# A change to a kernel

A Trainium2 kernel in raw Bass. Each change is traced through the code before it is run; then its result is given, and at the end why.

## The inputs

From the reference program:

~~~python
D_MODEL = 1024
BATCH = 1
SEQ = 256
DEPTH = 2
CHUNK = 64
WINDOW = 128
WIN_CHUNKS = WINDOW // CHUNK
WIN_KEYS = WIN_CHUNKS * CHUNK
ATTN_WIDTH = D_MODEL // 2
POOL_WIDTH = D_MODEL - ATTN_WIDTH
HEAD_DIM = 64
N_Q_HEADS = ATTN_WIDTH // HEAD_DIM
N_KV_HEADS = 2
Q_PER_KV = N_Q_HEADS // N_KV_HEADS
KV_WIDTH = N_KV_HEADS * HEAD_DIM
POOL_WINDOWS = (2, 4, 8, 16)
N_POOL_GROUPS = len(POOL_WINDOWS)
POOL_GROUP_WIDTH = POOL_WIDTH // N_POOL_GROUPS
IN_WIDTH = ATTN_WIDTH + 2 * KV_WIDTH + POOL_WIDTH
D_FF = 2816
N_EXPERTS = 8
TOP_K = 2
N_DENSE = (DEPTH + 1) // 2
N_MOE = DEPTH // 2
RMS_EPS = 1e-6
kernel_name = "hybrid_swa_sink_pool_moe_sandwich"
_drawn_inputs = setup_inputs
def setup_inputs(seed: int = 0) -> dict:
    key = jax.random.key(seed)
    ks = jax.random.split(key, 20)
    f = jnp.float32
    def nrm(k, shape, fan_in):
        return jax.random.normal(k, shape, f) * (fan_in ** -0.5)
    def gain(k, shape):
        return 1.0 + 0.1 * jax.random.normal(k, shape, f)
    return {
        "x": jax.random.normal(ks[0], (BATCH, SEQ, D_MODEL), f),
        "pre_mix_gain": gain(ks[1], (DEPTH, D_MODEL)),
        "w_in": nrm(ks[2], (DEPTH, D_MODEL, IN_WIDTH), D_MODEL),
        "attn_sinks": jax.random.normal(ks[3], (DEPTH, N_Q_HEADS), f),
        "pool_w": nrm(ks[4], (DEPTH, N_POOL_GROUPS, POOL_GROUP_WIDTH, POOL_GROUP_WIDTH), POOL_GROUP_WIDTH),
        "pool_scale": gain(ks[5], (DEPTH, POOL_WIDTH)),
        "attn_out_gain": gain(ks[6], (DEPTH, ATTN_WIDTH)),
        "pool_out_gain": gain(ks[7], (DEPTH, POOL_WIDTH)),
        "w_out": nrm(ks[8], (DEPTH, D_MODEL, D_MODEL), D_MODEL),
        "post_mix_gain": gain(ks[9], (DEPTH, D_MODEL)),
        "pre_ffn_gain": gain(ks[10], (DEPTH, D_MODEL)),
        "post_ffn_gain": gain(ks[11], (DEPTH, D_MODEL)),
        "dense_w_gate": nrm(ks[12], (N_DENSE, D_MODEL, D_FF), D_MODEL),
        "dense_w_up": nrm(ks[13], (N_DENSE, D_MODEL, D_FF), D_MODEL),
        "dense_w_down": nrm(ks[14], (N_DENSE, D_FF, D_MODEL), D_FF),
        "moe_router": nrm(ks[15], (N_MOE, D_MODEL, N_EXPERTS), D_MODEL),
        "moe_w_gate": nrm(ks[16], (N_MOE, N_EXPERTS, D_MODEL, D_FF), D_MODEL),
        "moe_w_up": nrm(ks[17], (N_MOE, N_EXPERTS, D_MODEL, D_FF), D_MODEL),
        "moe_w_down": nrm(ks[18], (N_MOE, N_EXPERTS, D_FF, D_MODEL), D_FF),
    }
def setup_inputs(seed=0):
    import zlib
    import numpy as np
    out = dict(_drawn_inputs(seed))
    spreads = {}
    factors = {}
    for name, (base, spread) in spreads.items():
        noise = np.random.default_rng([zlib.crc32(name.encode()), seed]).standard_normal(out[name].shape)
        drawn = base * np.exp(spread * noise) if base else spread * noise
        out[name] = __import__('jax').numpy.asarray(drawn.astype(out[name].dtype))
    for name, factor in factors.items():
        out[name] = (out[name] * factor).astype(out[name].dtype)
    return out
~~~

## The kernel

This version passes the check below. Parts that the changes do not touch are left out, as marked.

~~~python
from contextlib import ExitStack
import concourse.bass as bass
from concourse import mybir
F32 = mybir.dt.float32
F32R = mybir.dt.float32r
I32 = mybir.dt.int32
ACT = mybir.ActivationFunctionType
ALU = mybir.AluOpType
AX = mybir.AxisListType
P = 128
EPS = 1e-6
CHUNK = 64
HEAD_DIM = 64
N_HEADS = 8
POOL_WINDOWS = (2, 4, 8, 16)
PAD = 16
FAR = 2.0 ** 100
NOT_CHOSEN = -4096.0
PRE_MIX, POOL, ATTN, POST_MIX, PRE_FFN, POST_FFN = range(6)
T_MIX, T_OUT, T_FFN = range(3)
B_GU, B_TP, B_MISC, B_Y = 0, 2, 3, 4
B_HT, B_XG = 6, 7
B_LOGITS, B_PLACES, B_COUNTS, B_ALL, B_XG0 = 4, 4, 7, ((0, 1), (5, 6)), (3, 7)
B_XT = {T_MIX: (2, 4), T_OUT: (4, 6), T_FFN: (4, 6)}
B_KV, B_U, B_Q, B_KT, B_POOLED, B_POOL_OUT = (0, 2), (1, 0), (3, 7), 6, (1, 0), 1
B_WARM, B_GAIN_COLS, B_SCALES = 0, 7, 5
B_SCORES, B_ATTN, B_OUT = (4, 6), (4, 2), (0, 2)
AW = HEAD_DIM + 1
def build_trunk(nc, x, pre_mix_gain, w_in, attn_sinks, pool_w, pool_scale, attn_out_gain, pool_out_gain, w_out,
                post_mix_gain, pre_ffn_gain, post_ffn_gain, dense_w_gate, dense_w_up, dense_w_down, moe_router,
                moe_w_gate, moe_w_up, moe_w_down, out):
    _, S, D = x.shape
    DEPTH = w_in.shape[0]
    E, _, F = moe_w_gate.shape[1:]
    KT = D // P
    TT = S // P
    FC = 256
    NCH = F // FC
    HALF = D // 2
    NG = len(POOL_WINDOWS)
# ... lines 41 to 63 left out
    PIECES = 2 * NCH
    WIDE = 2 * FC
# ... lines 66 to 93 left out
    with ExitStack() as ctx:
        def sb(name, shape, dt=F32, at=ctx):
            return at.enter_context(nc.sbuf_tensor(name, shape, dt))
        def sem(name):
            return ctx.enter_context(nc.semaphore(name))
        lead = sb("lead", [P, 96])
        raw_gu = sb("raw_gu", [P, 2, KT, 2 * FC])
        raw_d = sb("raw_d", [P, 2, 2, D])
        hi_gu = sb("hi_gu", [P, 2, KT, 2 * FC], F32R)
        lo_gu = sb("lo_gu", [P, 2, KT, 2 * FC], F32R)
# ... lines 104 to 118 left out
        ident = sb("ident", [P, P])
        ident_r = sb("ident_r", [P, P], F32R)
# ... lines 121 to 125 left out
        recip_count = sb("recip_count", [P, NG, PAD])
# ... lines 127 to 135 left out
        bias = sb("bias", [P, TT, N_HEADS, P], F32R, at=mix)
        means0 = sb("means0", [P, NG, P], at=mix)
        means1 = sb("means1", [P, NG, P], at=mix)
# ... lines 139 to 142 left out
        u_rows = sb("u_rows", [P, TT, HALF], at=mix)
        pooled_t = sb("pooled_t", [P, TT, NG, P], at=mix)
# ... lines 145 to 151 left out
        means_prev = sb("means_prev", [P, NG, PAD], at=mix)
        v_rows = sb("v_rows", [P, TT, 2, AW], at=mix)
        v_mid = sb("v_mid", [P, 2, AW], at=mix)
        row_max = sb("row_max", [P, TT, N_HEADS], at=mix)
        top = sb("top", [P, TT, N_HEADS], at=mix)
        neg_top = sb("neg_top", [P, TT, N_HEADS], at=mix)
        sink_gap = sb("sink_gap", [P, TT, N_HEADS], at=mix)
        sink_exp = sb("sink_exp", [P, TT, N_HEADS], at=mix)
        denom_all = sb("denom_all", [P, TT, N_HEADS], at=mix)
        inv_denom = sb("inv_denom", [P, TT, N_HEADS], at=mix)
# ... lines 162 to 167 stand in the diff
            return ps[:, B_SCORES[t] + s // 4, (s % 4) * P:(s % 4 + 1) * P]
        def in_order(keys, t):
# ... lines 170 to 173 left out
        silu = sb("silu", [P, 2, FC])
# ... lines 175 to 202 left out
        before = sb("before", [P, P], F32R)
# ... lines 204 to 214 left out
        slot = sb("slot", [P, 2, TT, E + 1])
# ... lines 216 to 238 left out
        ps = ctx.enter_context(nc.psum_tensor("ps", [P, 8, 512], F32))
# ... lines 240 to 257 left out
        gu_loaded = [[sem(f"gu_loaded{b}_{h}") for h in range(2)] for b in range(2)]
# ... lines 259 to 263 left out
        gu_hi_done = sem("gu_hi_done")
        gu_lo_done = sem("gu_lo_done")
        gu_used = sem("gu_used")
        d_hi_done = sem("d_hi_done")
        d_lo_done = sem("d_lo_done")
        d_used = sem("d_used")
# ... lines 270 to 275 stand in the diff
        root_done = sem("root_done")
        rstd_done = sem("rstd_done")
# ... lines 278 to 285 left out
        u_mm = sem("u_mm")
        q_mm = sem("q_mm")
        k_turned = sem("k_turned")
        kv_copied = sem("kv_copied")
# ... lines 290 to 292 left out
        pooled_mm = sem("pooled_mm")
        pooled_copied = sem("pooled_copied")
# ... lines 295 to 365 left out
        scattered = sem("scattered")
# ... lines 367 to 374 stand in the diff
            gain_plan += [(2, l, POST_FFN)] if l == 0 else [(1, l, PRE_FFN), (0, l, POST_FFN)]
        def gain_of(l, n):
            at = next(i for i, g in enumerate(gain_plan) if g[1:] == (l, n))
# ... lines 378 to 380 left out
        def gain_level(s, fill):
# ... lines 382 to 392 left out
        def piece(parity, h, columns=None):
            if columns is None:
                return (slice(None), parity, slice(h * KT // 2, (h + 1) * KT // 2))
            return (slice(None), parity, slice(None), slice(columns, columns + FC))
# ... lines 397 to 402 stand in the diff
            if m < M_U1A:
                return slot, h, (slice(None), slot, slice(None), slice(h * FC, (h + 1) * FC))
            if m < M_OUT0A:
                return slot, h, (slice(None), slot, slice(h * KT // 2, (h + 1) * KT // 2), slice(0, FC))
            return slot, h, (slice(None), slot, slice(h * KT // 2, (h + 1) * KT // 2))
        def mix_count(l, m):
            return 2 * use_mix(l, 0) + m + 1
        block = ctx.enter_context(nc.Block())
        @block.sync
        def _(sp):
            def free_piece(use, h):
                if not (isinstance(use, int) and use < 2):
                    sp.wait_ge(gu_lo_done, use * 2 + (h - 3))
            W_IN_COLUMNS = {M_KV: HALF, M_U0: HALF + 2 * P, M_Q0: 0, M_Q1: FC, M_U1A: HALF + 4 * P, M_U1B: HALF + 4 * P}
            def load_mix(l, m):
                slot, h, _ = mix_piece(l, m)
                base = 2 * use_mix(l, 0)
# ... lines 420 to 429 left out
                if free > 0:
                    sp.wait_ge(gu_lo_done, free)
                k0, kn = (0, KT) if m < M_U1A else (h * KT // 2, KT // 2)
                if m < M_U1A:
                    to, c0, n = slice(h * FC, (h + 1) * FC), W_IN_COLUMNS[m], FC
                elif m < M_OUT0A:
                    to, c0, n = slice(0, FC), W_IN_COLUMNS[m], FC
                else:
                    to, c0, n = slice(0, WIDE), (m - M_OUT0A) // 2 * WIDE, WIDE
# ... lines 439 to 558 left out
        def _(pool):
            def load_gain(n):
                s, l, what = gain_plan[n]
                fill = gain_of(l, what)[1]
                if fill:
                    _, lf, former = [g for g in gain_plan[:n] if g[0] == s][-1]
# ... lines 565 to 575 left out
                    g = {POST_MIX: post_mix_gain, PRE_FFN: pre_ffn_gain, POST_FFN: post_ffn_gain}[what]
                    pool.dma_start(gains[s][:], wide(g)).then_inc(gain_loaded[s], 16)
# ... lines 578 to 583 stand in the diff
                for s in range(N_HEADS):
# ... lines 585 to 593 stand in the diff
                pool.wait_ge(masks_made, MASKS_FILLED)
                for g, w in enumerate(POOL_WINDOWS):
                    pool.affine_select(out=band[:, g, :], in_=band[:, g, :], compare_op=ALU.is_gt, fill=0.0, base=w,
                                       pattern=[[-1, P]], channel_multiplier=1).then_inc(masks_made, 1)
                    pool.affine_select(out=means_prev[:, g, :], in_=means_prev[:, g, :], compare_op=ALU.is_gt, fill=0.0,
# ... lines 599 to 604 stand in the diff
                pool.tensor_copy(v_mid[0:CHUNK, :, 0:HEAD_DIM], v_rows[0:CHUNK, 1, :, 0:HEAD_DIM]).then_inc(v_mid_ready, 1)
                pool.wait_ge(v_mid_ready, 2 * l + 1)
                pool.tensor_copy(v_mid[CHUNK:P, :, 0:HEAD_DIM], v_rows[CHUNK:P, 0, :, 0:HEAD_DIM]).then_inc(v_mid_ready, 1)
            pool.memset(ident[:], 0.0).then_inc(const_made, 1)
            pool.memset(eps[:], EPS).then_inc(const_made, 1)
            pool.wait_ge(const_made, 2)
            pool.affine_select(out=ident[:], in_=ident[:], compare_op=ALU.not_equal, fill=1.0, base=0,
                               pattern=[[-1, P]], channel_multiplier=1).then_inc(const_made, 1)
# ... lines 613 to 618 stand in the diff
            pool.wait_ge(gu_hi_done, 3)
            for n in (0, 1):
# ... lines 621 to 635 left out
            pool.iota(slot_iota[:], pattern=[[1, P]], base=0, channel_multiplier=0,
                      allow_small_or_imprecise_dtypes=True).then_inc(ffn_const_made, 1)
# ... lines 638 to 640 left out
            pool.iota(tok_iota[:], pattern=[[P, TT], [0, 2]], base=0, channel_multiplier=1,
                      allow_small_or_imprecise_dtypes=True).then_inc(ffn_const_made, 1)
            pool.iota(dest0[:], pattern=[[0, TT], [P, E - 1]], base=1, channel_multiplier=0,
                      allow_small_or_imprecise_dtypes=True).then_inc(ffn_const_made, 1)
            pool.wait_ge(ffn_const_made, 6)
            pool.affine_select(out=before0[:], in_=before0[:], compare_op=ALU.is_gt, fill=0.0, base=0,
                               pattern=[[1, P]], channel_multiplier=-1).then_inc(ffn_const_made, 1)
            pool.affine_select(out=tie[:], in_=tie[:], compare_op=ALU.is_gt, fill=0.0, base=0,
                               pattern=[[1, E], [-1, E]], channel_multiplier=0).then_inc(ffn_const_made, 1)
# ... lines 650 to 678 left out
        def _(act):
# ... lines 680 to 699 left out
            def split_mix(l, m):
                slot, h, at = mix_piece(l, m)
                act.wait_ge(gu_loaded[slot][h], 32 * (use_mix(l, m // 2) // 2 + 1))
                if m in (M_Q0, M_Q1) and l:
                    act.wait_ge(d_used, NCH)
                elif m in (M_U1A, M_U1B):
                    act.wait_ge(kv_mm, TT * (l + 1))
                elif m in (M_OUT0A, M_OUT0B):
                    act.wait_ge(q_mm, 2 * (l + 1))
                elif m in (M_OUT1A, M_OUT1B):
                    act.wait_ge(u_mm, 2 * TT * (l + 1))
                act.copy(hi_gu[at], raw_gu[at]).then_inc(gu_hi_done, 1)
            def split_first(l, j):
# ... lines 713 to 719 left out
                act.copy(hi_gu[at], raw_gu[at]).then_inc(gu_hi_done, 1)
            def norm(idx, src, junk_out, n):
# ... lines 722 to 724 left out
                act.activation(root[:, at], sum_sq[:, at], ACT.Sqrt, scale=1.0 / n,
                               bias=eps[:, 0:1]).then_inc(root_done, 1)
            def norm_by_halves(l, n, t, b, junk_rows=junk_squares, ready=lambda h: None):
# ... lines 728 to 736 left out
                act.activation(sum_sq[:, at], second, ACT.Identity, scale=1.0 / D, bias=eps[:, 0:1]).then_inc(sq_done, 1)
                act.wait_ge(sq_done, idx + 1)
                act.activation(root[:, at], first, ACT.Sqrt, scale=1.0 / D, bias=sum_sq[:, at]).then_inc(root_done, 1)
# ... lines 740 to 756 left out
            def copy_kv(l, t):
                act.wait_ge(kv_mm, TT * l + t + 1)
                r = scale_of(norm_id(l, PRE_MIX, t))
                act.activation(k_rows[:, t, :, :, :], ps[:, B_KV[t], 0:P].rearrange("p (g a d) -> p g a d", g=2, a=1)
                               .broadcast_to([P, 2, 2, HEAD_DIM]), ACT.Copy, scale=r).then_inc(kv_copied, 1)
                act.activation(v_rows[:, t, :, 0:HEAD_DIM], ps[:, B_KV[t], P:2 * P].rearrange("p (g d) -> p g d", g=2),
# ... lines 763 to 774 stand in the diff
                for s in range(N_HEADS):
                    act.activation(probs[t][:, s, :], scores_at(t, s), ACT.Exp,
                                   bias=neg_top[:, t, s:s + 1], scale=HEAD_DIM ** -0.5).then_inc(exp_done, 1)
                act.wait_ge(gap_ready, TT * l + t + 1)
                act.activation(sink_exp[:, t, :], sink_gap[:, t, :], ACT.Exp).then_inc(sink_exp_done, 1)
# ... lines 780 to 783 left out
            def head_norm(l, n, t):
# ... lines 785 to 788 left out
                c0 = HALF if n == POOL else 0
# ... lines 790 to 811 left out
            def mixing(l):
# ... lines 813 to 842 left out
                act.copy(scale_rows[:], ps[:, B_SCALES, 0:S]).then_inc(scales_copied, 1)
                if l == 0:
                    act.copy(gain_cols[:, 2 * KT:3 * KT], ps[:, B_SCALES, S:S + KT]).then_inc(gain_cols_ready, 1)
                act.wait_ge(k_turned, l + 1)
                act.copy(k_t[:], ps[:, B_KT, :].rearrange("p (g s) -> p g s", g=2)).then_inc(k_copied, 1)
                split_mix(l, M_OUT0A)
# ... lines 849 to 864 stand in the diff
                split_mix(l, M_OUT1B)
# ... lines 866 to 882 left out
                act.copy(router[:, :, 0, :], router_raw[:]).then_inc(router_hi_done, 1)
# ... lines 884 to 899 left out
            def network():
                def split_d(c, m):
# ... lines 902 to 905 left out
                    for k in range(2):
                        act.copy(hi_d[:, k, :], raw_d[:, c % 2, k, :]).then_inc(d_hi_done, 1)
                def turn(chunk, to=ht_hi):
                    act.wait_ge(h_turned, chunk + 1)
                    act.copy(to[:], ps[:, B_TP, :].rearrange("p (k s) -> p k s", k=2)).then_inc(ht_hi_done, 1)
# ... lines 911 to 1100 left out
        def _(pe):
# ... lines 1102 to 1138 left out
            def spread_scales(l):
                if l == 0:
                    pe.wait_ge(ffn_rows_loaded, 16)
                    pe.transpose(ps[:, B_SCALES, S:S + KT], gain_rows[0:KT, 1, :], ident[0:KT, 0:KT])
                pe.wait_ge(rstd_done, norm_id(l, PRE_MIX, TT - 1) + 1)
                for t in range(TT):
# ... lines 1145 to 1153 stand in the diff
                return last
            def cols_times(slot, c0, o):
                for k in range(KT):
                    last = mm3(o, hi_gu[:, slot, k, c0:c0 + P], lo_gu[:, slot, k, c0:c0 + P], xt_hi[:, k, :],
                               xt_lo[:, k, :], k == 0, k == KT - 1)
                return last
            def weights_ready(l, m, k):
                if l == 0 and m in (M_KV, M_U0) and k < KT // 2:
                    pe.wait_ge(first_lo, m + 1)
                else:
                    pe.wait_ge(gu_lo_done, mix_count(l, m))
            def kv(l, t, between=None):
                def ready(k):
                    if between and k == KT // 2:
                        between()
                    raw_ready(l, T_MIX, t, k)
# ... lines 1170 to 1183 stand in the diff
                    last = cols_times(use_mix(l, 1) % 2, n * FC + m * P, ps[:, B_Q[n], m * S:(m + 1) * S])
                last.then_inc(q_mm, 1)
            def turn_keys(l):
                pe.wait_ge(kv_copied, 2 * TT * (l + 1))
                for g in range(2):
                    for t in range(TT):
                        last = pe.transpose(in_order(ps[:, B_KT, g * S:(g + 1) * S], t),
# ... lines 1191 to 1196 left out
            def score_products(l, t):
                for m in range(4):
                    for r in range(2):
# ... lines 1200 to 1205 left out
                        for c, own in enumerate((keys[:, CHUNK:3 * CHUNK], in_order(keys, 1))):
                            at = slice(c * CHUNK, (c + 1) * CHUNK)
                            last = pe.matmul(scores_at(t, 4 * r + m)[at], q_t[rows64, m, P + c * CHUNK:P + (c + 1) * CHUNK],
                                             own, start=False, stop=True, skip_group_check=True)
                last.then_inc(scores_mm, 1)
            def turn_probs(l, t):
                pe.wait_ge(exp_done, N_HEADS * (TT * l + t + 1))
                for s in range(N_HEADS):
                    last = pe.transpose(scores_at(t, s), probs[t][:, s, :], ident[:])
                last.then_inc(probs_turned, 1)
            def attend(l, t):
                pe.wait_ge(probs_copied_a, TT * l + t + 1)
                pe.wait_ge(probs_copied_v, TT * l + t + 1)
                if t:
# ... lines 1220 to 1240 stand in the diff
                pe.wait_ge(pool_w_loaded, 16 * (l + 1))
                if t:
                    pe.wait_ge(pool_scaled, TT * l + 1)
                for g in range(NG):
                    last = pe.matmul(ps[:, B_POOL_OUT, g * P:(g + 1) * P], pooled_t[:, t, g, :], pool_w_sb[:, g, :],
                                     start=True, stop=True)
                last.then_inc(pool_mm, 1)
            def out_products(l, t, n, after):
                slot = use_mix(l, W_IN_USES + n) % 2
                a = slice(t * P, (t + 1) * P)
                for k in range(KT):
                    if t == 0 and k % (KT // 2) == 0:
                        pe.wait_ge(gu_lo_done, mix_count(l, M_OUT0A + 2 * n + k // (KT // 2)))
# ... lines 1254 to 1264 left out
            def mixing(l):
                if l == 0:
                    pe.wait_ge(zeros_warm, 1)
                    warm(4)
                    turn_raw(l, T_MIX, 0, turn_gains)
                    warm(4)
# ... lines 1271 to 1276 stand in the diff
                    kv(l, 1)
                q(l, 0)
                spread_scales(l)
                turn_keys(l)
# ... lines 1281 to 1287 stand in the diff
                score_biases(0)
# ... lines 1289 to 1305 stand in the diff
                out_products(l, 0, 1, {0: lambda: turn_rows(l, T_OUT, 1)})
# ... lines 1307 to 1341 left out
            def all_piece(j, t, between=None):
                hi, lo = flat_piece(hi_gu, piece_slot(0, j)), flat_piece(lo_gu, piece_slot(0, j))
                a = slice(t * P, (t + 1) * P)
                pe.wait_ge(gu_lo_done, piece_of(0, 0, j) + (PIECE0 + 1))
# ... lines 1346 to 1642 left out
            pe.wait_ge(const_made, 4)
# ... lines 1644 to 1654 left out
        def _(dve):
            steps = [0]
            def link(ins):
                steps[0] += 1
                ins.then_inc(vec_step, 1)
                dve.wait_ge(vec_step, steps[0])
            def split_gu(use, parity, h, columns=None):
                dve.wait_ge(gu_hi_done, use * 2 + (h + 1))
                at = piece(parity, h, columns)
                dve.tensor_tensor(lo_gu[at], raw_gu[at], hi_gu[at].bitcast(F32), ALU.subtract
                                  ).then_inc(gu_lo_done, 1)
            def split_mix(l, m):
                dve.wait_ge(gu_hi_done, mix_count(l, m))
# ... lines 1668 to 1673 stand in the diff
                if half == 0:
                    dve.wait_ge(first_hi, m + 1)
                else:
                    dve.wait_ge(gu_hi_done, mix_count(0, m))
                dve.tensor_tensor(lo_gu[at], raw_gu[at], hi_gu[at].bitcast(F32), ALU.subtract
                                  ).then_inc(first_lo if half == 0 else gu_lo_done, 1)
# ... lines 1680 to 1698 left out
            def scale_of(idx):
                at = norm_column(idx)
                dve.wait_ge(root_done, idx + 1)
                dve.reciprocal(rstd[:, at], root[:, at]).then_inc(rstd_done, 1)
# ... lines 1703 to 1710 left out
            def pre_norm(l, n, t):
                s, fill = gain_of(l, n)
                r = scale_of(norm_id(l, n, t))
                dve.wait_ge(gain_loaded[s], gain_level(s, fill))
                dve.scalar_tensor_tensor(rows[:, t, :], x_res[:, t, :], r, gains[s][:], ALU.mult, ALU.mult
                                         ).then_inc(rows_ready, 1)
            def weighted_halves(l, n, t, b, to=rows):
                s, fill = gain_of(l, n)
                dve.wait_ge(gain_loaded[s], gain_level(s, fill))
                for h in range(2):
# ... lines 1721 to 1723 left out
                    dve.tensor_tensor(to[:, t, cols], ps[:, b + h, :], gains[s][:, cols], ALU.mult).then_inc(vec_step, 1)
# ... lines 1725 to 1735 left out
            def post_norm(l, n, t, src):
                s, fill = gain_of(l, n)
                r = scale_of(norm_id(l, n, t))
# ... lines 1739 to 1762 stand in the diff
                link(dve.tensor_reduce(row_max[:, t, :], banks(B_SCORES[t], 2).rearrange("p (s k) -> p s k", k=P), AX.X,
                                       ALU.max))
                sink = sinks[:, l, :].rearrange("p (m r) -> p r m", r=2)
                by = lambda x: x[:, t, :].rearrange("p (r m) -> p r m", r=2)
                link(dve.scalar_tensor_tensor(by(top), by(row_max), HEAD_DIM ** -0.5, sink, ALU.mult, ALU.max))
                dve.tensor_scalar(neg_top[:, t, :], top[:, t, :], -1.0, None, ALU.mult).then_inc(top_ready, 1)
                dve.tensor_tensor(by(sink_gap), sink, by(top), ALU.subtract).then_inc(gap_ready, 1)
# ... lines 1770 to 1773 left out
            def attention_out(l, t):
                dve.wait_ge(attn_mm, TT * l + t + 1)
                dve.wait_ge(sink_exp_done, TT * l + t + 1)
                mixed = ps[:, B_ATTN[t]:B_ATTN[t] + 2, 0:4 * AW].rearrange("p r (m c) -> p r m c", c=AW)
                by = lambda x: x[:, t, :].rearrange("p (r m) -> p r m", r=2)
                link(dve.tensor_tensor(by(denom_all), mixed[:, :, :, HEAD_DIM], by(sink_exp), ALU.add))
                link(dve.reciprocal(inv_denom[:, t, :], denom_all[:, t, :]))
                dve.tensor_tensor(rows[:, t, 0:HALF].rearrange("p (m r d) -> p m r d", r=2, d=HEAD_DIM),
# ... lines 1782 to 1787 stand in the diff
                dve.wait_ge(pool_mm, TT * l + t + 1)
                dve.tensor_tensor(rows[:, t, HALF:D], ps[:, B_POOL_OUT, :], gains[s][:, 0:HALF], ALU.mult
                                  ).then_inc(pool_scaled, 1)
            def head_norm(l, n, t):
                s, fill = gain_of(l, ATTN)
                dve.wait_ge(gain_loaded[s], gain_level(s, fill))
                c0 = HALF if n == POOL else 0
# ... lines 1795 to 1801 left out
            def mixing(l):
                if l == 0:
# ... lines 1804 to 1811 left out
                    split_mix(l, M_Q0)
# ... lines 1813 to 1819 stand in the diff
                    raw_low(l, T_MIX, 0, 1)
                    post_halves(0, POST_FFN, 1, B_Y + 2)
                    split_mix(l, M_Q0)
# ... lines 1823 to 1826 left out
                    split_mix(l, M_Q1)
                split_mix(l, M_U1A)
                split_mix(l, M_U1B)
                copy_q(l, 0)
# ... lines 1831 to 1847 stand in the diff
                split_mix(l, M_OUT1B)
# ... lines 1849 to 1876 left out
            def first_hidden(idx):
                _, t, place = FIRST_HIDDEN[idx]
                dve.wait_ge(silu_done, idx + 1)
                dve.scalar_tensor_tensor(hidden[:, place, :], ps[:, FIRST_BANKS[idx], FC:2 * FC], ffn_scale(t),
                                         silu[:, place, :], ALU.mult, ALU.mult).then_inc(h_done, 1)
            def ffn_scale(t):
                return rstd[:, norm_column(norm_id(0, PRE_FFN, t))]
            def network():
                def split_d(c, chunk, between=None):
                    for k in range(2):
# ... lines 1887 to 1892 left out
                        dve.tensor_tensor(lo, raw_d[:, c % 2, k, :], hi.bitcast(F32), ALU.subtract).then_inc(d_lo_done, 1)
# ... lines 1894 to 2070 left out
            def experts():
# ... lines 2072 to 2106 left out
                for n in range(2):
                    ks = slice(n * 4, (n + 1) * 4)
                    dve.wait_ge(last_hi_done, n + 1)
                    dve.scalar_tensor_tensor(half_of(xt_lo, 0)[:, ks, :], ps[:, B_Y + n, :].rearrange("p (k s) -> p k s", k=4),
                                             slot_gate[:, 0:1], half_of(xt_hi, 0)[:, ks, :].bitcast(F32), ALU.mult,
                                             ALU.subtract).then_inc(last_lo_done, 1)
# ... lines 2113 to 2118 left out
            def finish(t):
                s, fill = gain_of(1, POST_FFN)
                dve.tensor_tensor(rows[:, t, :], acc[:, t, :], gains[s][:], ALU.mult).then_inc(gained, 1)
# ... lines 2122 to 2124 left out
            def overflow_experts():
# ... lines 2126 to 2129 left out
                with dve.Fori(0, E // 2) as i:
                    for q in (E, E + 1):
# ... lines 2132 to 2137 left out
                        dve.tensor_tensor(half_of(xt_lo, q % 2), banks(B_HT, 2).rearrange("p (k s) -> p k s", k=KT),
                                          half_of(xt_hi, q % 2).bitcast(F32), ALU.subtract).then_inc(over_lo_done, 1)
# ... lines 2140 to 2148 left out
                        for t in range(TT):
                            dve.wait_ge(scattered, e * TT + (t + 1))
                            dve.scalar_tensor_tensor(acc[:, t, :], banks(B_HT, 2), gates[:, t, bass.ds(e, 1)],
                                                     acc[:, t, :], ALU.mult, ALU.add).then_inc(expert_added, 1)
                dve.wait_ge(expert_added, TT * E)
# ... lines 2154 to 2163 stand in the diff
                    network()
            count = experts()
# ... lines 2166 to 2189 left out
~~~

## The check

Each version is built for the chip and then run in the instruction-level simulator with its race detector on. The run must end, and the outputs must be finite and agree with the reference within bounds. A version can fail by a data race, a semaphore race, a deadlock, NaN or inf, wrong values, a read of memory that it has not written, or a refusal by the build. The simulator fills memory that was never written with NaN and refuses most reads of bytes that still belong to an earlier tile.

## Change 1, to the kernel above

~~~diff
--- before.py
+++ after.py
@@ -162,6 +162,7 @@
         mix.close()
         probs = (probs0, probs1)
         far = u_rows[:, 0, 0:TT * P].rearrange("p (t s) -> p t s", t=TT)
+        opposite = pooled_t[:, 0].rearrange("p g s -> p (g s)")[:, 0:TT * P].rearrange("p (t s) -> p t s", t=TT)
         slope_row = u_rows[:, 0, TT * P:TT * P + N_HEADS]
         band = u_rows[:, 1, :].rearrange("p (g s) -> p g s", g=NG)
         def scores_at(t, s):
@@ -270,6 +271,7 @@
         const_made = sem("const_made")
         masks_made = sem("masks_made")
         attn_const_made = sem("attn_const_made")
+        counts_inverted = sem("counts_inverted")
         v_mid_ready = sem("v_mid_ready")
         ffn_const_made = sem("ffn_const_made")
         sq_done = sem("sq_done")
@@ -367,8 +369,9 @@
         expert_added = sem("expert_added")
         out_stored = sem("out_stored")
         FINAL = TT * (2 * DEPTH - 1)
-        MASKS_FILLED = 2 + NG + N_HEADS + 3
+        MASKS_FILLED = 7 + NG + N_HEADS + 2
         MASKS = MASKS_FILLED + 2 * NG
+        ATTN_CONSTS = 7 + NG
         gain_plan = []
         for l in range(DEPTH):
             gain_plan += [(1, l, ATTN), (2, l, POOL), (0, l, POST_MIX)]
@@ -397,6 +400,7 @@
         FIRST_BANKS = (B_GU, B_GU + 1, B_MISC, B_GU + 1)
         FIRST_HIDDEN = [(0, 0, 1), (1, 0, 0), (0, 1, 1), (1, 1, 1)]
         U_ORDER = [(0, 0), (1, 0), (0, 1), (1, 1)]
+        EARLY, LATE = range(KT // 2), range(KT // 2, KT)
         M_KV, M_U0, M_Q0, M_Q1, M_U1A, M_U1B, M_OUT0A, M_OUT0B, M_OUT1A, M_OUT1B = range(2 * MIX_USES)
         def mix_piece(l, m):
             slot, h = use_mix(l, m // 2) % 2, m % 2
@@ -578,6 +582,8 @@
             def make_masks():
                 pool.iota(far, pattern=[[0, TT], [-1, P]], base=0, channel_multiplier=1,
                           allow_small_or_imprecise_dtypes=True).then_inc(masks_made, 1)
+                pool.iota(opposite, pattern=[[0, TT], [1, P]], base=0, channel_multiplier=-1,
+                          allow_small_or_imprecise_dtypes=True).then_inc(masks_made, 1)
                 pool.memset(band[:], 1.0).then_inc(masks_made, 1)
                 for g, w in enumerate(POOL_WINDOWS):
                     pool.memset(means_prev[:, g, :], 1.0 / w).then_inc(masks_made, 1)
@@ -585,9 +591,16 @@
                     h = (s % 4) * 2 + s // 4
                     slope = 2.0 ** (-8.0 * (h + 1) / N_HEADS)
                     pool.memset(slope_row[:, s:s + 1], -slope * HEAD_DIM ** 0.5).then_inc(masks_made, 1)
-                pool.wait_ge(masks_made, 2 + NG + N_HEADS)
+                pool.wait_ge(masks_made, 3 + NG + N_HEADS)
+                pool.affine_select(out=far, in_=far, compare_op=ALU.is_gt, fill=0.0, base=0,
+                                   pattern=[[0, TT], [-1, P]], channel_multiplier=1).then_inc(masks_made, 1)
+                pool.affine_select(out=opposite, in_=opposite, compare_op=ALU.is_gt, fill=0.0, base=0,
+                                   pattern=[[0, TT], [1, P]], channel_multiplier=-1).then_inc(masks_made, 1)
                 pool.affine_select(out=band[:], in_=band[:], compare_op=ALU.is_gt, fill=0.0, base=1,
                                    pattern=[[0, NG], [1, P]], channel_multiplier=-1).then_inc(masks_made, 1)
+                pool.wait_ge(masks_made, 6 + NG + N_HEADS)
+                pool.tensor_tensor(far, far, opposite, ALU.add).then_inc(masks_made, 1)
+                pool.wait_ge(masks_made, 7 + NG + N_HEADS)
                 pool.memset(far[0:CHUNK, 0, CHUNK:P], FAR).then_inc(masks_made, 1)
                 pool.iota(far[0:CHUNK, 1, CHUNK:P], pattern=[[-1, CHUNK]], base=P - CHUNK, channel_multiplier=1,
                           allow_small_or_imprecise_dtypes=True).then_inc(masks_made, 1)
@@ -599,6 +612,26 @@
                                        base=w - P, pattern=[[-1, PAD]], channel_multiplier=1).then_inc(masks_made, 1)
                 pool.memset(v_rows[:, :, :, HEAD_DIM:AW], 1.0).then_inc(masks_made, 1)
                 pool.memset(v_mid[:, :, HEAD_DIM:AW], 1.0).then_inc(masks_made, 1)
+            def make_constants():
+                pool.tensor_copy(ident_r[:], ident[:]).then_inc(attn_const_made, 1)
+                pool.wait_ge(masks_made, MASKS + 2)
+                for g, w in enumerate(POOL_WINDOWS):
+                    pool.tensor_scalar(means1[:, g, :], band[:, g, :], 1.0 / w, None, ALU.mult).then_inc(attn_const_made, 1)
+                pool.wait_ge(attn_const_made, 1 + NG)
+                own = ident[:].rearrange("p (a s) -> p a s", a=1).broadcast_to([P, NG, P])
+                pool.tensor_tensor(means1[:], means1[:], own, ALU.subtract).then_inc(attn_const_made, 1)
+                pool.wait_ge(attn_const_made, 2 + NG)
+                by_head = slope_row.rearrange("p (s a) -> p s a", a=1).broadcast_to([P, N_HEADS, P])
+                for t in range(TT):
+                    pool.tensor_tensor(bias[:, t, :, :], far[:, t:t + 1, :].broadcast_to([P, N_HEADS, P]), by_head, ALU.mult
+                                       ).then_inc(attn_const_made, 1)
+                pool.tensor_copy(means0[:], means1[:]).then_inc(attn_const_made, 1)
+                pool.wait_ge(attn_const_made, 5 + NG)
+                pool.wait_ge(counts_inverted, 1)
+                pool.tensor_tensor(means0[:, :, 0:PAD], band[:, :, 0:PAD], recip_count[:], ALU.mult).then_inc(attn_const_made, 1)
+                pool.wait_ge(attn_const_made, 6 + NG)
+                own = ident[:, 0:PAD].rearrange("p (a s) -> p a s", a=1).broadcast_to([P, NG, PAD])
+                pool.tensor_tensor(means0[:, :, 0:PAD], means0[:, :, 0:PAD], own, ALU.subtract).then_inc(attn_const_made, 1)
             def gather_values(l):
                 pool.wait_ge(masks_made, MASKS + 2)
                 pool.wait_ge(kv_copied, 2 * TT * (l + 1))
@@ -613,6 +646,7 @@
             pool.iota(recip_count[:], pattern=[[0, NG], [1, PAD]], base=1, channel_multiplier=0,
                       allow_small_or_imprecise_dtypes=True).then_inc(const_made, 1)
             make_masks()
+            make_constants()
             pool.dma_start(sinks[:].rearrange("p l h -> p (l h)"),
                            attn_sinks.rearrange("(a l) h -> a (l h)", a=1).broadcast_to([P, DEPTH * N_HEADS])
                            ).then_inc(sinks_loaded, 16)
@@ -763,12 +797,12 @@
                                ACT.Copy, scale=r).then_inc(kv_copied, 1)
             def copy_u(l, t):
                 act.wait_ge(u_mm, 2 * TT * l + U_ORDER.index((1, t)) + 1)
-                act.wait_ge(attn_const_made, 1)
+                act.wait_ge(attn_const_made, ATTN_CONSTS)
                 act.activation(u_rows[:, t, :], ps[:, B_U[t], :], ACT.Copy, scale=scale_of(norm_id(l, PRE_MIX, t))
                                ).then_inc(u_copied, 1)
-            def copy_pooled(l, t):
-                act.wait_ge(pooled_mm, TT * l + t + 1)
-                act.copy(pooled_t[:, t, :, :], ps[:, B_POOLED[t], :].rearrange("p (g s) -> p g s", g=NG)
+            def copy_pooled_end(l):
+                act.wait_ge(pooled_mm, TT * l + 2)
+                act.copy(pooled_t[:, 1, :, :], ps[:, B_POOLED[1], :].rearrange("p (g s) -> p g s", g=NG)
                          ).then_inc(pooled_copied, 1)
             def softmax(l, t):
                 act.wait_ge(top_ready, TT * l + t + 1)
@@ -849,16 +883,15 @@
                 copy_u(l, 0)
                 split_mix(l, M_OUT0B)
                 softmax(l, 0)
-                copy_pooled(l, 0)
+                softmax(l, 1)
                 copy_probs(l, 0)
-                softmax(l, 1)
-                copy_u(l, 1)
                 act.activation(spare[:, 1:2], eps[:, 0:1], ACT.Sqrt)
                 head_norm(l, POOL, 0)
                 head_norm(l, ATTN, 0)
-                copy_pooled(l, 1)
+                copy_u(l, 1)
                 copy_probs(l, 1)
                 transposed(l, T_OUT, 0)
+                copy_pooled_end(l)
                 split_mix(l, M_OUT1A)
                 head_norm(l, POOL, 1)
                 head_norm(l, ATTN, 1)
@@ -1145,9 +1178,9 @@
                     r = rstd[:, norm_column(norm_id(l, PRE_MIX, t))]
                     last = pe.transpose(ps[:, B_SCALES, t * P:(t + 1) * P], r.broadcast_to([P, P]), ident[:])
                 last.then_inc(scales_spread, 1)
-            def tokens_times(l, slot, c0, t, o, ready):
+            def tokens_times(l, slot, c0, t, o, ready, ks=range(KT)):
                 a = slice(t * P, (t + 1) * P)
-                for k in range(KT):
+                for k in ks:
                     ready(k)
                     last = mm3(o, xt_hi[:, k, a], xt_lo[:, k, a], hi_gu[:, slot, k, c0:c0 + FC],
                                lo_gu[:, slot, k, c0:c0 + FC], k == 0, k == KT - 1)
@@ -1170,14 +1203,17 @@
                     if t == 0 and k % (KT // 2) == 0:
                         weights_ready(l, M_KV, k)
                 tokens_times(l, use_mix(l, 0) % 2, 0, t, ps[:, B_KV[t], 0:FC], ready).then_inc(kv_mm, 1)
-            def u(l, n, t, between=None):
+            def u(l, n, t, between=None, ks=range(KT)):
                 def ready(k):
                     if between and k == KT // 2:
                         between()
                     if (n, t) == (0, 0) and k % (KT // 2) == 0:
                         weights_ready(l, M_U0, k)
                 slot = use_mix(l, 2 * n) % 2
-                tokens_times(l, slot, (FC, 0)[n], t, ps[:, B_U[t], n * FC:(n + 1) * FC], ready).then_inc(u_mm, 1)
+                at = n ^ t
+                last = tokens_times(l, slot, (FC, 0)[n], t, ps[:, B_U[t], at * FC:(at + 1) * FC], ready, ks)
+                if KT - 1 in ks:
+                    last.then_inc(u_mm, 1)
             def q(l, n):
                 pe.wait_ge(gu_lo_done, mix_count(l, (M_Q0, M_Q1)[n]))
                 for m in range(2):
@@ -1220,21 +1256,18 @@
                     pe.wait_ge(v_mid_ready, 2 * (l + 1))
                 for s in range(N_HEADS):
                     o = ps[:, B_ATTN[t] + s // 4, (s % 4) * AW:(s % 4 + 1) * AW]
-                    if t == 0:
-                        last = pe.matmul(o, probs[t][:, s, :], v_rows[:, 0, s % 4 // 2, :], start=True, stop=True)
-                        continue
-                    for c, v in enumerate((v_mid[:, s % 4 // 2, :], v_rows[:, 1, s % 4 // 2, :])):
+                    for c, v in enumerate(((v_rows[:, 0], v_rows[:, 0]), (v_mid[:], v_rows[:, 1]))[t]):
                         at = slice(c * CHUNK, (c + 1) * CHUNK)
-                        last = pe.matmul(o[at], probs[t][:, s, at], v, start=True, stop=True)
+                        last = pe.matmul(o[at], probs[t][:, s, at], v[:, s % 4 // 2, :], start=True, stop=True)
                 last.then_inc(attn_mm, 1)
             def pool_means(l, t):
                 pe.wait_ge(u_copied, TT * l + t + 1)
                 for g in range(NG):
-                    c = slice(g * P, (g + 1) * P)
-                    o = ps[:, B_POOLED[t], c]
-                    last = pe.matmul(o, u_rows[:, t, c], (means0, means1)[t][:, g, :], start=True, stop=t == 0)
+                    own, former = (slice(n * P, (n + 1) * P) for n in (g ^ 2 * t, g))
+                    o = ps[:, B_POOLED[t], g * P:(g + 1) * P]
+                    last = pe.matmul(o, u_rows[:, t, own], (means0, means1)[t][:, g, :], start=True, stop=t == 0)
                     if t:
-                        last = pe.matmul(o[:, 0:PAD], u_rows[:, 0, c], means_prev[:, g, :], start=False, stop=True)
+                        last = pe.matmul(o[:, 0:PAD], u_rows[:, 0, former], means_prev[:, g, :], start=False, stop=True)
                 last.then_inc(pooled_mm, 1)
             def pool_products(l, t):
                 pe.wait_ge(pooled_copied, TT * l + t + 1)
@@ -1271,6 +1304,7 @@
                     kv(l, 0, lambda: turn_raw(l, T_MIX, 1))
                     kv(l, 1)
                     u(l, 0, 0)
+                    u(l, 0, 1, ks=EARLY)
                 else:
                     kv(l, 0)
                     u(l, 0, 0, lambda: turn_raw(l, T_MIX, 1))
@@ -1281,7 +1315,7 @@
                 q(l, 1)
                 pe.wait_ge(gu_lo_done, mix_count(l, M_U1B))
                 u(l, 1, 0)
-                pe.wait_ge(attn_const_made, 1)
+                pe.wait_ge(attn_const_made, ATTN_CONSTS)
                 pe.wait_ge(masks_made, MASKS + 2)
                 pe.wait_ge(k_copied, l + 1)
                 pe.wait_ge(q_copied, 2 * (l + 1))
@@ -1289,17 +1323,17 @@
                 score_biases(1)
                 score_products(l, 0)
                 score_products(l, 1)
-                u(l, 0, 1)
+                u(l, 0, 1, ks=LATE if l == 0 else range(KT))
                 pool_means(l, 0)
                 turn_probs(l, 0)
                 pool_products(l, 0)
+                attend(l, 0)
                 u(l, 1, 1)
-                attend(l, 0)
-                pool_means(l, 1)
                 turn_probs(l, 1)
                 turn_rows(l, T_OUT, 0)
+                pool_means(l, 1)
+                attend(l, 1)
                 pool_products(l, 1)
-                attend(l, 1)
                 xt_ready(l, T_OUT, 0)
                 out_products(l, 0, 0, {})
                 pe.wait_ge(pool_scaled, TT * (l + 1))
@@ -1668,6 +1702,13 @@
                 at = mix_piece(l, m)[2]
                 dve.tensor_tensor(lo_gu[at], raw_gu[at], hi_gu[at].bitcast(F32), ALU.subtract
                                   ).then_inc(gu_lo_done, 1)
+            def split_half_of(l, m, half):
+                dve.wait_ge(gu_hi_done, mix_count(l, m))
+                slot, h, _ = mix_piece(l, m)
+                at = (slice(None), slot, slice(h * KT // 2 + 2 * half, h * KT // 2 + 2 * half + 2))
+                split = dve.tensor_tensor(lo_gu[at], raw_gu[at], hi_gu[at].bitcast(F32), ALU.subtract)
+                if half:
+                    split.then_inc(gu_lo_done, 1)
             def split_half(m, half):
                 slot, h, _ = mix_piece(0, m)
                 at = (slice(None), slot, slice(half * KT // 2, (half + 1) * KT // 2), slice(h * FC, (h + 1) * FC))
@@ -1739,24 +1780,10 @@
                 dve.wait_ge(gain_loaded[s], gain_level(s, fill))
                 link(dve.scalar_tensor_tensor(rows[:, t, :], src, r, gains[s][:], ALU.mult, ALU.mult))
                 dve.tensor_tensor(x_res[:, t, :], x_res[:, t, :], rows[:, t, :], ALU.add).then_inc(x_updated, 1)
-            def make_constants():
-                link(dve.tensor_scalar(recip_count[:, 0, :], recip_count[:, 0, :], float(POOL_WINDOWS[0]), None, ALU.min))
-                for g, w in enumerate(POOL_WINDOWS[1:], 1):
+            def invert_counts():
+                for g, w in enumerate(POOL_WINDOWS):
                     link(dve.tensor_scalar(recip_count[:, g, :], recip_count[:, g, :], float(w), None, ALU.min))
-                link(dve.reciprocal(recip_count[:], recip_count[:]))
-                dve.tensor_copy(ident_r[:], ident[:])
-                dve.wait_ge(masks_made, MASKS)
-                link(dve.scalar_tensor_tensor(far, far, -1.0, far, ALU.mult, ALU.max))
-                by_head = slope_row.rearrange("p (s a) -> p s a", a=1).broadcast_to([P, N_HEADS, P])
-                for t in range(TT):
-                    dve.tensor_tensor(bias[:, t, :, :], far[:, t:t + 1, :].broadcast_to([P, N_HEADS, P]), by_head, ALU.mult)
-                for g, w in enumerate(POOL_WINDOWS):
-                    link(dve.scalar_tensor_tensor(means1[:, g, :], band[:, g, :], 1.0 / w, ident[:], ALU.mult, ALU.subtract))
-                link(dve.tensor_copy(means0[:], means1[:]))
-                own = ident[:, 0:PAD].rearrange("p (a s) -> p a s", a=1).broadcast_to([P, NG, PAD])
-                link(dve.tensor_tensor(means0[:, :, 0:PAD], band[:, :, 0:PAD], recip_count[:], ALU.mult))
-                dve.tensor_tensor(means0[:, :, 0:PAD], means0[:, :, 0:PAD], own, ALU.subtract
-                                  ).then_inc(attn_const_made, 1)
+                dve.reciprocal(recip_count[:], recip_count[:]).then_inc(counts_inverted, 1)
             def attention_max(l, t):
                 dve.wait_ge(scores_mm, TT * l + t + 1)
                 dve.wait_ge(sinks_loaded, 16)
@@ -1782,6 +1809,10 @@
                                   mixed[:, :, :, 0:HEAD_DIM].rearrange("p r m d -> p m r d"),
                                   inv_denom[:, t, :].rearrange("p (r m a) -> p m r a", r=2, a=1)
                                   .broadcast_to([P, 4, 2, HEAD_DIM]), ALU.mult).then_inc(attn_scaled, 1)
+            def copy_pooled_start(l):
+                dve.wait_ge(pooled_mm, TT * l + 1)
+                dve.tensor_copy(pooled_t[:, 0, :, :], ps[:, B_POOLED[0], :].rearrange("p (g s) -> p g s", g=NG)
+                                ).then_inc(pooled_copied, 1)
             def pool_out(l, t):
                 s, fill = gain_of(l, POOL)
                 dve.wait_ge(gain_loaded[s], gain_level(s, fill))
@@ -1813,7 +1844,6 @@
                     scale_of(norm_id(l, PRE_MIX, 0))
                     scale_of(norm_id(l, PRE_MIX, 1))
                     split_mix(l, M_Q1)
-                    make_constants()
                 else:
                     post_halves(0, POST_FFN, 0, B_Y)
                     raw_low(l, T_MIX, 0, 0)
@@ -1831,17 +1861,19 @@
                 copy_q(l, 1)
                 split_mix(l, M_OUT0A)
                 attention_max(l, 0)
-                split_mix(l, M_OUT0B)
                 attention_max(l, 1)
+                split_half_of(l, M_OUT0B, 0)
+                copy_pooled_start(l)
                 copy_probs(l, 0)
                 pool_out(l, 0)
                 attention_out(l, 0)
                 head_norm(l, POOL, 0)
                 head_norm(l, ATTN, 0)
+                split_half_of(l, M_OUT0B, 1)
                 copy_probs(l, 1)
                 low_part(l, T_OUT, 0)
+                attention_out(l, 1)
                 pool_out(l, 1)
-                attention_out(l, 1)
                 split_mix(l, M_OUT1A)
                 head_norm(l, POOL, 1)
                 head_norm(l, ATTN, 1)
@@ -2154,10 +2186,11 @@
                 for t in range(TT):
                     finish(t)
             dve.memset(hi_gu[:, 1, KT - 1, :].bitcast(F32), 0.0).then_inc(zeros_warm, 1)
+            dve.wait_ge(const_made, 4)
+            invert_counts()
             dve.wait_ge(gain_cols_turned, 1)
             dve.tensor_copy(gain_cols[:, 0:2 * KT], ps[:, B_GAIN_COLS, 0:2 * KT]).then_inc(gain_cols_ready, 1)
             dve.wait_ge(gain_cols_ready, 1)
-            dve.wait_ge(const_made, 4)
             for l in range(DEPTH):
                 mixing(l)
                 if l == 0:
~~~

### Trace

1. Hunks in order.
- `opposite`: view of `pooled_t[:, 0]`, first 256 floats. New semaphore `counts_inverted`.
- `MASKS_FILLED = 7+4+8+2 = 21`, `MASKS = 29`, `ATTN_CONSTS = 11`. `EARLY` is k 0..3, `LATE` is k 4..7.
- Pool `make_masks`: |distance| built from two iotas, two selects and an add. New Pool `make_constants` writes `ident_r`, `means1`, `bias`, `means0`.
- ACT: `copy_u` waits for 11; `copy_pooled_end` covers t=1 only; order changed.
- PE: `tokens_times` takes `ks`; `u` writes column half `n ^ t` of `B_U[t]`; `attend` splits t=0; `pool_means` reads `g ^ 2*t`; `u(0,0,1)` is split into EARLY and LATE; order changed.
- DVE: `split_half_of`, `invert_counts`, `copy_pooled_start`, order changed, `const_made` wait moved up.

2. Counts of `masks_made`. Two iotas, the band memset, 4 and 8 memsets give 15, and the wait is `3+NG+N_HEADS` = 15. Three selects give 18, matching `6+NG+N_HEADS`. The add gives 19, matching `7+NG+N_HEADS`. The memset and the iota give 21 = `MASKS_FILLED`. Eight selects give 29 and two memsets 31 = `MASKS + 2`. Every wait is the full count issued so far.

3. Values of `far`. `far` = p − s is kept where p − s > 0, and `opposite` = s − p is kept where s − p > 0. The sum is |p − s|. The patch `far[0:64, 1, 64:128]` = 64 + p − j is at least 64 − 63 = 1, and `FAR` is positive. The old absolute value left both patches unchanged, so the values agree.

4. `attn_const_made`. The `ident_r` copy gives 1 and four scalings give 5 = `1+NG`. The subtract gives 6 = `2+NG`. Two `bias` writes and the copy give 9 = `5+NG`, the multiply 10 = `6+NG`, the last subtract 11. `ident_r` reads `ident` after its select: that select precedes `make_masks` on the same queue, but the first `masks_made` wait does not count it. `ident` is written and read on the same partitions, and later waits cover later Pool completions, so this stays a minor suspicion. `recip_count`: Pool iota (fourth `const_made`), DVE `wait_ge(const_made, 4)`, then `counts_inverted`, then the Pool read; there is no cycle. All Pool operands are in SBUF. Is a Pool write of `F32R` (`ident_r`, `bias`) legal? The Trainium skill does not say, so this stays open.

5. `opposite` against `copy_pooled_start`. DVE writes `pooled_t[:, 0]` after `pooled_mm >= 1`. PE issues `pool_means(0,0)` after `pe.wait_ge(masks_made, MASKS + 2)`, which includes the add at count 19. The overwrite is ordered behind the last read.

6. Is bank 0 free for `u(0,0,1, ks=EARLY)`? `B_U[1]` = 0 and `B_KV[0]` = 0. With n=0, t=1, `at` = 1, so the write goes to columns 256:512 of bank 0. `kv(0,0)` left its result in `ps[:, 0, 0:256]`. ACT reads it in `copy_kv(0,0)`: `act.wait_ge(kv_mm, TT*l+t+1)` = 1, then `scale_of(norm_id(l, PRE_MIX, t))`, then two activations on `ps[:, B_KV[t], 0:P]` and `P:2*P`. The new PE sequence is `kv(0,0)`, `kv(0,1)`, `u(0,0,0)`, `u(0,0,1,EARLY)`. The `ready` of `u` waits only for `(n, t) == (0, 0)`, on `first_lo` and `gu_lo_done`. The first PE wait on `kv_copied` is in `turn_keys`, after `q(l, 0)` and `spread_scales`, so it comes later than the early matmuls.

7. Is there an indirect order? `weights_ready(0, M_U0, 4)` waits `gu_lo_done >= mix_count(0, M_U0)`, which follows the ACT high split of M_U0. The start of ACT `mixing` (lines 813 to 842) is left out, so the position of `copy_kv(0,0)` against that split is not printed. On DVE, `scale_of(norm_id(l, PRE_MIX, 0))` stands after `split_mix(l, M_Q0)`, and `gu_lo_done` counts in m order, so the low split of M_U0 (m=1) precedes M_Q0 (m=2). `copy_kv` needs the `rstd` value that this `scale_of` produces. Hence `copy_kv(0,0)` can start only after the M_U0 split is done, and it cannot be an ancestor of it. Nothing printed places the ACT read of bank 0 before or after the PE writes to bank 0. The Trainium skill, PSUM — Partial Sum Buffer, states that two engines on one bank and quadrant collide even at disjoint columns. Both accesses span all 128 partitions. The `n ^ t` swap separates the bytes but not the bank, and the conflict is unordered.

8. Accumulation across the split. EARLY sets `start` at k=0 in bank 0, clearing bits but not the kv data. LATE resumes with k=4..7 without start. Does another start hit bank 0 in between? `q` uses banks 3 and 7, `spread_scales` 5, `turn_keys` 6, `u(1,0)` bank 1, scores 4 to 7. `warm` calls on `B_WARM` = 0 are printed only before `kv`; the score bias body is left out. On the printed lines the partial sum survives. `u_mm` increments only with k=7, so the order (0,0), (1,0), (0,1), (1,1) still equals `U_ORDER`.

9. Column swap. For t=1, n=0 lands at 256:512 and n=1 at 0:256, so group g sits at block g ^ 2. `g ^ 2 * t` parses as `g ^ (2*t)`: g=0 reads block 2, g=1 block 3, g=3 block 1. `former` reads unswapped t=0 rows at g. `u(l,1,1)` starts in bank 0 after the LATE group has ended. The mapping is right.

10. `pooled_copied` now has two writers. DVE increments for t=0. ACT increments after `pooled_mm >= 2l+2`, and `pool_means(l,1)` follows `pool_products(l,0)`, which waited for 2l+1. The increments are ordered by that chain.

11. `split_half_of(M_OUT0B)`. h=1 gives k 4:6 and 6:8; only the second increments. The first half is followed by linked DVE steps. On DVE the order stays OUT0A, OUT0B, OUT1A. Deadlock check on the new orders: `copy_pooled_start` needs `pool_means(0)`, which needs `copy_u(0)`, issued before the softmaxes. `attend(1)` needs DVE `copy_probs(1)`, and `attention_out(1)` now precedes `pool_out(1)`, as on PE. `copy_pooled_end` needs `pool_means(1)`, which follows `turn_rows(T_OUT,0)` and `copy_u(1)`, both reachable. No cycle shows.

12. Bank reuse in the reorder. `attend(1)` writes banks 2 and 3 while ACT copies bank 0. `pool_products(1)` waits `pool_scaled`. `attend(0)` writes banks 4 and 5 after both probability copies. Splitting t=0 puts the two matmuls on different quadrants, each with start.

13. Weighing. The counts, values and column mapping hold. The fault met first is in steps 6 and 7: the early `u(0,0,1)` matmuls write bank 0 with no order against the ACT reads of `copy_kv(0,0)` in the same bank. It depends on no particular schedule, since the ordering edge is absent. The `F32R` writes on Pool remain a lesser possibility of refusal. The forecast is a PSUM bank conflict reported as a data race.

Verdict before the run: it fails with a data race (chance of passing: 24 in 100).

### Result

The version failed with a data race.

~~~text
PsumBankConflict: PSUM bank conflict (core 0): Activation READ(ps) and the earlier PE WRITE(ps) both use PSUM bank 0, partitions 0-31, and nothing orders them: the earlier instruction is PE instruction #109 and engine Activation is only synchronized with PE instructions through #49.
Prior Instruction I-4203 :  PE Matmult out=[dt.float32@ps_set+256:[[4096, 128], [1, 256]]] in=[dt.float32r@hi_gu_set+1792:[[8192, 128], [1, 256]], dt.float32r@xt_lo_set+896:[[2048, 128], [1, 128]]] start_tensor_calc=False stop_tensor_calc=False tile_size=(128, 128) tile_position=(0, 0) 
Current Instruction I-1857 : ACT Activation wait:S[rstd_done]>=1 out=[dt.float32@k_rows_set:[[512, 128], [1, 256]]] in=[dt.float32@ps_set:[[4096, 128], [64, 2], [0, 2], [1, 64]], 0, dt.float32@rstd_set:[[24, 128], [1, 1]], 0] func=ActivationFunctionType.Copy  update:S[kv_copied]++1
~~~

## Trying a fix

Step 6 found this: `u(l, 0, 1, ks=EARLY)` contains PE #109, which writes `ps` from column 256. The ACT reader is `copy_kv(0, 0)`, synchronized only through #49. PE needs `kv_copied >= 2`, covering both key and value reads, immediately before that call.

~~~diff
--- before.py
+++ after.py
@@ -1305,4 +1305,5 @@
                     kv(l, 1)
                     u(l, 0, 0)
+                    pe.wait_ge(kv_copied, 2)
                     u(l, 0, 1, ks=EARLY)
                 else:
~~~

Both activations of `copy_kv(0, 0)` increment `kv_copied`, so a count of 2 orders both bank 0 reads before the early group. The message shows the reader synchronized with PE only through #49, so its path does not appear to need the delayed matmuls and a deadlock is unlikely. The likely ACT order is token 0 before token 1. A second fault in the reordered attention, or in a left-out user of bank 0, remains the main risk. Chance of passing: 80 in 100.

The patched version passed the check.

The pass confirms that the wait for 2 orders both ACT reads of bank 0 before the early group, with no deadlock; the patched version was not run on a chip. The patch cures the fault. It gives up the overlap of that group with `copy_kv(0, 0)`. PE takes its instructions in order, so `q(l, 0)` and the later calls stand behind the wait too. The rest of the change is kept. The ACT order of token 0 before token 1 was a guess at left-out lines, called likely in the forecast.

## Why change 1 failed

The rule comes from the Trainium skill, PSUM — Partial Sum Buffer: two engines on one bank and quadrant collide even at disjoint columns. In the earlier kernel the wait on `kv_copied` in `turn_keys` protected `u(l, 0, 1)`, because the whole call followed it. Dropping `at = n ^ t` would be no cure, as it only chooses columns within the bank. A chip would be harmed whenever the two accesses overlap: a collision error and wrong reads (not run).

The trace in hindsight. The forecast was right. Steps 6 and 7 decided it, naming the early `u` write to columns 256:512 of bank 0 against `copy_kv(0, 0)`. Step 7 lacked the start of ACT `mixing` and argued through `rstd`; the `rstd_done` wait in the message supports that. Step 8 rested on the left-out score bias body and on unprinted `warm` calls; the patched version keeps the split accumulation in bank 0 and gives values within bounds. The doubt over Pool writes of `F32R` is settled for the build, which accepted them; the patched version keeps them. The `ident_r` copy, which step 4 left as a minor suspicion, also stands in the patched version, whose simulator pass settles nothing about the chip.

To carry over. When a matmul is moved earlier on PE, find which engine still reads or writes the same bank and quadrant, and check that a wait, direct or through another engine, orders that access before the new position. Moving the output to other columns of the same bank and quadrant does not replace that wait.
